# A change to a kernel

A Trainium2 kernel in raw Bass. Each change is traced through the code before it is run; then its result is given, and at the end why.

## The inputs

From the reference program:

~~~python
D_MODEL = 1024
BATCH = 1
SEQ = 512
DEPTH = 2
DEC_BATCH = 8
DEC_SEQ = 4
PAST_LEN = 1024
PAGE_SIZE = 128
N_MIXERS = 2
N_NSA = (DEPTH + 1) // 2
N_ML = DEPTH // 2
NSA_HEADS = 16
NSA_KV_HEADS = 4
NSA_HPG = NSA_HEADS // NSA_KV_HEADS
HEAD_DIM = D_MODEL // NSA_HEADS
CMP_LEN = 32
CMP_STRIDE = 16
CMP_HID = HEAD_DIM
SEL_BLK = 64
SEL_TOPK = 16
WINDOW = 512
Q_BLK = 128
FORCE_BONUS = 1e4
NSA_Q_W = NSA_HEADS * HEAD_DIM
NSA_KV_W = NSA_KV_HEADS * HEAD_DIM
NSA_IN = NSA_Q_W + 6 * NSA_KV_W + 3 * NSA_HEADS
ML_HEADS = 8
ML_DQK = D_MODEL // (2 * ML_HEADS)
ML_DV = D_MODEL // ML_HEADS
ML_CHUNK = 64
ML_QK_W = ML_HEADS * ML_DQK
ML_V_W = ML_HEADS * ML_DV
ML_IN = 2 * ML_QK_W + 2 * ML_V_W + 2 * ML_HEADS
D_FF = 4 * D_MODEL
CONV_W = 3
RMS_EPS = 1e-6
MASK_NEG = -1e30
kernel_name = "nsa_mlstm_hybrid_decode_step"
~~~

The reference program's inputs, by name, type and shape:

~~~text
x_prompt: float32 [1, 512, 1024]
x_sample: float32 [8, 4, 1024]
cache_nsa_kv: float32 [1, 80, 128, 4, 4, 64]
cache_nsa_win: float32 [1, 8, 512, 2, 4, 64]
state_mlstm_C: float32 [1, 8, 8, 128, 64]
state_mlstm_n: float32 [1, 8, 8, 64]
state_mlstm_m: float32 [1, 8, 8]
state_ffn_conv: float32 [2, 8, 2, 8192]
page_table: int32 [8, 8]
norm_g: float32 [2, 4, 1024]
w_nsa_in: float32 [1, 1024, 2608]
w_nsa_out: float32 [1, 1024, 1024]
w_cmp1: float32 [1, 2, 32, 64, 64]
w_cmp2: float32 [1, 2, 64, 64]
cmp_pos: float32 [1, 32, 2, 64]
w_ml_in: float32 [1, 1024, 3088]
b_ml_gate: float32 [1, 2, 8]
ml_head_norm: float32 [1, 1024]
w_ml_out: float32 [1, 1024, 1024]
w_ffn_up: float32 [2, 1024, 8192]
ffn_conv_w: float32 [2, 3, 8192]
ffn_conv_b: float32 [2, 8192]
w_ffn_down: float32 [2, 4096, 1024]
~~~

## The kernel

This version passes the check below. Parts that the changes do not touch are left out, as marked.

~~~python
from contextlib import ExitStack
import concourse.bass as bass
import numpy as np
from concourse import mybir
F32 = mybir.dt.float32
I32 = mybir.dt.int32
ALU = mybir.AluOpType
ACT = mybir.ActivationFunctionType
AX = mybir.AxisListType.X
P = 128
D = 1024
KT = D // P
SEQ = 512
NB, NS = 8, 4
SMP = NB * NS
T = SEQ + SMP
HALF = T // 2
# ... lines 18 to 21 left out
FLOOR = -1e26
# ... lines 23 to 26 left out
NCMP, NCMP_P = 63, 31
# ... lines 28 to 32 left out
RING = 4
# ... lines 34 to 80 left out
class Chain:
    def __init__(self, eng, sem, base=0):
        self.eng, self.sem, self.base, self.k = eng, sem, base, 0
    def link(self, ins):
# ... lines 85 to 92 stand in the diff
M_DN = [M_AO + 8, 0]
M_MG = M_DN[0] + 16
# ... lines 95 to 106 left out
XE_ORDER = ["gains", "d0", "x0", "d1", "x1", "h0", "d2", "h1", "d3", "h2", "d4", "h3", "h4", "rest"]
XE = {name: n + 1 for n, name in enumerate(XE_ORDER)}
RAW = {0: 1, 1: 3, 2: 7, 3: 11, 4: 17}
# ... lines 110 to 115 stand in the diff
def summed(idx, h):
    return 1 + SUM_ORDER.index((idx, h))
W_Q, W_KV, W_AO = 0, 4, 10
# ... lines 119 to 121 left out
FU = 32
FD = 16
DN_RING = (2, 3, 0)
DN_LOADS = (6, 5, 5)
DN_ORDER = [(d, j) for ds in ((0, 1),) for js in ((0, 1, 2), (3, 4, 5, 6)) for d in ds for j in js]
DN_ORDER += [(d, j) for d in range(2, FD) for j in range(7)]
# ... lines 128 to 135 stand in the diff
        return M_AO + 2 * (k - W_AO + 1)
    if W_ML - RING <= k < W_ML:
        return M_DN[0] + (16, 14, 15, 16)[k - W_ML + RING]
# ... lines 139 to 141 left out
def loaded(k):
    skipped = 2 if k >= W_ML + 10 and k % RING < 2 else 0
    return 16 * (k // RING + Q_LOADS + (AO_LOADS - 1 if k >= W_AO else 0) - skipped)
def trunk(nc, A, O, at, n_const):
    ctx = ExitStack()
    with ctx:
# ... lines 148 to 151 left out
        PS = ctx.enter_context(nc.psum_tensor("PS", [P, 8, 512], F32))
        XT = sb("XT", KT * T)[:, :].rearrange("p (k t) -> p k t", k=KT)
        HTF = sb("HT", KT * T)
        HT = HTF[:, :].rearrange("p (k t) -> p k t", k=KT)
        OT = HT
        CONST = sb("CONST", n_const)
        ring = sb("ring", RING * SLOT)
        R = ring[:, :].rearrange("p (s k c) -> p s k c", s=RING, k=KT)
        NG = sb("NG", 64)
# ... lines 161 to 168 left out
        RT = sb("RT", T)
        RR = sb("RR", T)
        PT_I = sb("PT_I", PAGES * NB, I32, 1)
        ARENA = 30900
        arena = sb("arena", ARENA)
        def const(name, dims=None, **kw):
            c, rows, n = at[name]
            ap = CONST[0:rows, c:c + n]
            return ap.rearrange(dims, **kw) if dims else ap
        ident = CONST[:, at["ident"][0]:at["ident"][0] + P]
        def area(start):
            place = [start]
            def take(size, dims=None, rows=P, **kw):
                c = place[0]
                place[0] += size
                assert place[0] <= ARENA, place[0]
                ap = arena[0:rows, c:c + size]
                return ap.rearrange(dims, **kw) if dims else ap
            take.place = place
            return take
# ... lines 189 to 193 left out
        QT = a(KT * T, "p (n t) -> p n t", n=KT)
# ... lines 195 to 203 left out
        CT = a(3 * 512, "p (s g c j) -> p s g c j", s=3, g=4, c=2)
# ... lines 205 to 209 left out
        scratch_at = a.place[0]
# ... lines 211 to 216 left out
        b_ = area(ct_at)
        PB = b_(6 * 512, "p (s c) -> p s c", s=6)
        x_ = area(0)
        XR = x_(5 * D, "p (i c) -> p i c", i=5)
# ... lines 221 to 226 stand in the diff
        f = area(0)
        YT = f(32 * T, "p (k t) -> p k t", k=32)
        U = f(4 * 562, "p (s c) -> p s c", s=4)
# ... lines 230 to 238 left out
        XS = arena[:, ARENA - KT * T:ARENA - KT * T + 12 * HALF].rearrange("p (s k t) -> p s k t", s=3, k=4)
        z0_ = ARENA - KT * T + 12 * HALF
        P1T = [RT[:, 0:HALF], RT[:, HALF:T]]
        Q7T = [RR[:, 0:HALF], RR[:, HALF:T]]
# ... lines 243 to 272 left out
        KTW = [KTS[:, b, :, 0:SEQ] for b in range(2)]
        s_ = area(scratch_at)
        KTB = [s_(2048, "p (g t) -> p g t", g=2) for _ in range(2)]
        SP_ = s_(1664)
        QB = s_(4 * ROWS, "p (b g r) -> p b g r", b=2, g=2)
# ... lines 278 to 284 left out
        QM = m_(4 * T, "p (n t) -> p n t", n=4)
        KM = m_(4 * T, "p (n t) -> p n t", n=4)
# ... lines 287 to 300 left out
        TK = m_(160, "p (i q h) -> p i q h", i=5, q=4)
# ... lines 302 to 318 left out
        s_par, s_wg, s_w1, s_pt = sem("s_par"), sem("s_wg"), sem("s_w1l"), sem("s_pt")
        s_w = [sem(f"s_ring{i}") for i in range(RING)]
        s_cst, s_xp, s_xe = sem("s_cst"), sem("s_xp"), sem("s_xe")
        s_sq, s_ss, s_rt, s_nrm = sem("s_sq"), sem("s_ss"), sem("s_rt"), sem("s_nrm")
        s_sqz, s_sqx = sem("s_sqz"), sem("s_sqx")
        s_dc, s_gth = sem("s_dc"), sem("s_gth")
        s_mm = sem("s_mm")
        s_qe, s_kve, s_ge, s_tk, s_tke = sem("s_qe"), sem("s_kve"), sem("s_ge"), sem("s_tk"), sem("s_tke")
# ... lines 327 to 330 left out
        s_pr, s_ev, s_ac, s_su, s_xs, s_c1, s_cva = (
            sem(n) for n in ("s_pr", "s_ev", "s_ac", "s_su", "s_xs", "s_c1", "s_cva"))
# ... lines 333 to 1587 left out
        def ml_dve(dve, chain):
# ... lines 1589 to 1743 left out
            for u in range(16):
# ... lines 1745 to 1774 left out
                ps = PS[:, 3, 0:2 * W129].rearrange("p (h v) -> p h v", h=2)
# ... lines 1776 to 1874 left out
        def up_blocks(l, g):
            ka, kg = up_slots(l, g)
            c = slice((g % 2) * P, (g % 2) * P + P)
            a_, g_ = R[:, ka % RING], R[:, kg % RING]
            return g_[:, 0:4, c], g_[:, 4:8, c], a_[:, 0:4, c], a_[:, 4:8, c]
# ... lines 1880 to 1885 stand in the diff
            return slice(h * HALF, (h + 1) * HALF)
# ... lines 1887 to 1893 left out
        def halves(ap, n=T):
            return ap.rearrange("p (h c) -> p h c", h=2)
        @block.sync
# ... lines 1897 to 1903 stand in the diff
            sp.dma_start(XR[:, 0, :], A["x_prompt"][0, 0:P, :]).then_inc(s_x, 16)
# ... lines 1905 to 1908 left out
            for n in range(8):
                gp, h = divmod(n, HPG)
                for g2 in range(2):
                    c0, w0 = (n % 2) * P + g2 * HD, ((2 * gp + g2) * HPG + h) * HD
                    sp.dma_start(R[:, n // 2, :, c0:c0 + HD], w_in[:, :, w0:w0 + HD]).then_inc(s_w[n // 2], 16)
            sp.dma_start(WG[:, :, 0:48], w_in[:, :, 2560:2608]).then_inc(s_wg, 16)
            sp.dma_start(PT_I[0:1, :], A["page_table"].rearrange("b p -> (b p)").rearrange("(a n) -> a n", a=1))\
                .then_inc(s_pt, 16)
            sp.dma_start(CONST[:, P:n_const], A["const"][:, P:n_const]).then_inc(s_wg, 16)
            sp.wait_ge(s_xe, XE["rest"])
# ... lines 1919 to 1929 left out
            for k in range(4):
# ... lines 1931 to 1936 left out
                for gp in range(2):
                    for g2 in range(2):
                        sp.dma_start(R[64 * g2:64 * g2 + 64, kk % RING, 4 * gp:4 * gp + 4, :],
                                     w_out_rows[2 * gp + g2, :, :, k * 256:(k + 1) * 256].rearrange("h d c -> d h c"))\
                            .then_inc(s_w[kk % RING], 16)
            for c in range(2):
                sp.dma_start(WG[:, :, 32 * c:32 * c + 8], w_ml[:, :, 3072 + 8 * c:3080 + 8 * c]).then_inc(s_wg, 16)
            def ffn_loads(l):
                sp.wait_ge(s_mm, (M_AO0 + 3, M_MO0 + 1)[l])
# ... lines 1946 to 1950 left out
                for k in range(32):
                    k0 = W_UP[l] + k
                    i, j = divmod(k, 4)
# ... lines 1954 to 1965 stand in the diff
                        .then_inc(s_dw[d % 3], 16)
# ... lines 1967 to 1969 left out
            sp.wait_ge(s_mm, M_DN[1] + 15)
# ... lines 1971 to 1974 left out
            for n, (i, hf) in enumerate(PIECES):
                sp.wait_ge(s_nrm, normed(7, 0) + n + 1)
                c = slice(hf * 512, (hf + 1) * 512)
                dst = yp[i, :, c] if i < 4 else O["y_sample"].rearrange("b s c -> (b s) c")[:, c]
                sp.dma_start(dst, YR[0:TILES[i][1], i, c]).then_inc(s_fo, 16)
            sp.wait_ge(s_fo, 160)
        @block.tensor
        def _(pe):
            mm, tr = nc.tensor.matmul, nc.tensor.transpose
            def arrived(k):
                pe.wait_ge(s_w[k % RING], loaded(k))
# ... lines 1986 to 2061 left out
            def chunk(bank, lhs, src):
                for k in range(KT):
                    for hf in range(2):
                        last = mm(PS[:, bank + hf, 0:HALF], lhs(k), src[:, k, hf * HALF:(hf + 1) * HALF],
# ... lines 2066 to 2085 stand in the diff
                        arrived(W_KV + 2 * pr + s)
                    r0 = (W_KV + 2 * pr) % RING
# ... lines 2088 to 2093 stand in the diff
                                          start=(k == 0), stop=(k == KT - 1))
                            else:
                                for j in range(4):
                                    last = mm(PS[32 * j:32 * j + 32, m % 4, 0:P], HT[:, k, SEQ:T],
                                              R[:, r0 + j // 2, k, (j % 2) * P:(j % 2 + 1) * P],
                                              start=(k == 0), stop=(k == KT - 1))
                        last.then_inc(s_mm, 1)
# ... lines 2101 to 2107 left out
                pe.wait_ge(s_wg, 32)
# ... lines 2109 to 2200 left out
            def ffn(l):
# ... lines 2202 to 2210 left out
                def product(bank, lhs, rhs, first, done, later=None):
                    for k in range(4):
                        if later is not None:
                            later(k)
                        last = mm(PS[:, bank, 0:HALF], lhs[:, k, :], rhs(k), start=(first and k == 0),
                                  stop=(done and k == 3))
                    return last
                b11 = lambda k: HT[:, k, 0:HALF]
                b21 = lambda k: HT[:, 4 + k, 0:HALF]
                b22 = lambda k: HT[:, 4 + k, HALF:T]
                t1 = lambda k: HT[:, k, HALF:T]
# ... lines 2222 to 2248 stand in the diff
                        product(bank(0), a11, b11, True, True).then_inc(s_pr, 1)
                    if g == 0:
                        pe.wait_ge(s_nrm, normed(2 + 4 * l, 0) + 8)
                        product(bank(3), a12, b21, True, True).then_inc(s_pr, 1)
                        product(7, up_blocks(l, 1)[0], b11, True, True).then_inc(s_pr, 1)
                        x_sum(2 + 4 * l, 1, 5, range(KT))
                        if l == 0:
                            state_turns()
                        pe.wait_ge(s_sie, 2 * (l + 1))
                        if l:
                            residual_out()
# ... lines 2260 to 2290 stand in the diff
                        if q in (0, 3, 4):
# ... lines 2292 to 2294 left out
                for d, j in DN_ORDER[l]:
                    halves_apart = l == 0 and d == FD - 1
# ... lines 2297 to 2303 stand in the diff
                        if d < 4:
                            pe.wait_ge(s_y, FU * l + 8 * (kg + 1))
# ... lines 2306 to 2309 left out
                    if j >= 2 and j != 6:
                        pe.wait_ge(s_su, su + (0, 0, 4, 1, 2, 3)[j])
                    lhs = (a11, a12, s4, s3, a21, s2, a22)[j]
# ... lines 2313 to 2319 left out
                    if j == (4 if halves_apart else 6):
                        last.then_inc(s_mm, 1)
# ... lines 2322 to 2385 left out
        def _(act):
            copy = nc.scalar.copy
            def setup():
                def root_sum(i):
# ... lines 2390 to 2395 left out
                    nc.scalar.activation(XS0[1][0:rows, i:i + 1], XS0[0][0:rows, i:i + 1], ACT.Sqrt, bias=eps[0:rows, 0:1],
                                         scale=1.0 / D).then_inc(s_sq, 1)
# ... lines 2398 to 2420 left out
            def root(idx, h, bank):
                act.wait_ge(s_ss, summed(idx, h))
                nc.scalar.activation(RT[:, half(h)], PS[:, bank, 0:HALF], ACT.Sqrt, bias=eps[:, 0:1],
                                     scale=1.0 / D).then_inc(s_rt, 1)
            def out_chunk(idx, m0, h, j):
# ... lines 2426 to 2428 left out
                nc.scalar.activation(ZT[:, m, half(h)], PS[:, out_bank(idx, j), 0:HALF], ACT.Copy,
                                     scale=NG[:, 8 * idx + m:8 * idx + m + 1]).then_inc(s_z, 1)
# ... lines 2431 to 2456 left out
            def state_copies(l):
                act.wait_ge(s_sip, l + 1)
                for g in range(2):
                    copy(UB[:, 32 * g:32 * (g + 1), :].rearrange("p c r -> p (c r)"), PS[:, 1 + g, :]).then_inc(s_sie, 1)
# ... lines 2461 to 2471 left out
            def gained(idx, k, cols):
# ... lines 2473 to 2485 stand in the diff
                        act.wait_ge(s_cm, a_ - 2)
                    act.wait_ge(s_cte, a_)
                    for g2, dst, src in turned(a_, 4 + a_ % 2):
                        last = copy(dst, src)
                    last.then_inc(s_cte, 1)
                act.wait_ge(s_mm, M_GATE + 1)
                for h in range(2):
                    nc.scalar.activation(GR[:, half(h)], PS[64 * h:64 * h + 48, 0, 0:HALF], ACT.Sigmoid).then_inc(s_ge, 1)
            def ffn(l):
                cw = CW[:, :].rearrange("p (l j c) -> p l j c", l=2, j=3)
                cb = CB[:, :].rearrange("p (l c) -> p l c", l=2)
                def newest(g):
# ... lines 2498 to 2504 stand in the diff
                        nc.scalar.activation(CV[:, 2 * (g % 2) + ag, :], U[:, 2 * (g % 2) + ag, 2:562], ACT.Identity,
                                             bias=cb[:, l, n:n + 1], scale=cw[:, l, 2, n:n + 1]).then_inc(s_c1, 1)
                def gelu(g):
                    act.wait_ge(s_cvd, 2 * (FU * l + g) + 1)
                    nc.scalar.activation(CV[:, 2 * (g % 2), :], CV[:, 2 * (g % 2), :], ACT.Gelu_apprx_tanh)\
                        .then_inc(s_gel, 1)
                for g in range(FU):
                    u = FU * l + g
                    if g:
# ... lines 2514 to 2520 stand in the diff
                newest(FU - 1)
                gelu(FU - 1)
                for cp in range(4):
                    c = 4 * l + cp
# ... lines 2525 to 2531 stand in the diff
                            nc.scalar.activation(SQ[:, 2 * c2:2 * c2 + 2, :], ZT[:, 2 * c2:2 * c2 + 2, :], ACT.Square)\
# ... lines 2533 to 2536 left out
                        if l:
                            for part in range(3):
                                act.wait_ge(s_sop, part + 2)
                                w = 512 if part < 2 else P
                                copy(SO[1][:, 512 * part:512 * part + w], PS[:, 4, 0:w]).then_inc(s_soe, 1)
# ... lines 2542 to 2545 left out
                    for j, done, dst in copied:
                        act.wait_ge(s_dp, 6 * c + done)
                        copy(dst, PS[:, (7 * cp + j) % 8, 0:HALF]).then_inc(s_da, 1)
# ... lines 2549 to 2579 left out
        def _(dve):
            v = nc.vector
            chain = Chain(dve, s_dc)
            def setup():
# ... lines 2584 to 2593 left out
                def scaled_tile(i):
                    t0, rows = TILES[i]
                    for hf in range(2):
                        dve.wait_ge(s_xp, NORMAL[i] + hf + 1)
                        ps = PS[:, 4 * (i % 2) + 2 + hf, :].rearrange("p (k t) -> p k t", k=4)
                        last = v.tensor_tensor(HT[:, 4 * hf:4 * hf + 4, t0:t0 + rows], ps,
                                               NG[:, 4 * hf:4 * hf + 4].unsqueeze(2).to_broadcast([P, 4, rows]), ALU.mult)
                    last.then_inc(s_xe, 1)
                dve.wait_ge(s_xp, 1)
                v.tensor_copy(NG[:, :], PS[:, 7, 0:64]).then_inc(s_xe, 1)
# ... lines 2604 to 2607 left out
                dve.wait_ge(s_xe, XE["gains"])
                scaled_tile(0)
                diagonal(2)
                scaled_tile(1)
                diagonal(3)
# ... lines 2613 to 2618 stand in the diff
                dve.wait_ge(s_xp, 22)
                v.tensor_copy(HN[:, :], PS[:, 3, 0:8])
                v.tensor_copy(POS[:, :], PS[:, 3, 8:40])
                v.tensor_copy(CW[:, :], PS[:, 7, 0:384])
                v.tensor_copy(CB[:, :], PS[:, 7, 384:512]).then_inc(s_xe, 1)
# ... lines 2624 to 2644 left out
            def joined_runs(idx, cols, plain=()):
                runs = ((0, 2), (2, 4), (4, 6), (6, 7), (7, 8))
                def join(n):
                    a_, b_ = runs[n]
# ... lines 2649 to 2683 left out
            def before_ml():
                joined_gained(3, half(0))
                inverse(3, 1, half(1))
                inverse(4, 0, half(0))
                scaled(4, 0)
# ... lines 2689 to 2695 stand in the diff
                        dve.wait_ge(s_mm, M_KV + m + 1)
                        if i < 4:
# ... lines 2698 to 2714 left out
            def rows_copy(a_):
# ... lines 2716 to 2720 left out
                for g2, dst, src in turned(a_, 4 + a_ % 2):
                    last = v.tensor_copy(dst, src)
                last.then_inc(s_cte, 1)
            tt, add, sub = v.tensor_tensor, ALU.add, ALU.subtract
            def weight_sums(l, g, part):
# ... lines 2726 to 2732 stand in the diff
                    else:
                        for k in up_slots(l, g):
                            dve.wait_ge(s_w[k % RING], loaded(k))
# ... lines 2736 to 2742 stand in the diff
                    dve.wait_ge(s_su, n + 2)
                    tt(s2, a21, a11, sub).then_inc(s_su, 1)
                    dve.wait_ge(s_su, n + 3)
                    tt(s4, a12, s2, sub).then_inc(s_su, 1)
            def token_sums(l):
                b11, b12, b21, b22 = HT[:, 0:4, 0:HALF], HT[:, 0:4, HALF:T], HT[:, 4:8, 0:HALF], HT[:, 4:8, HALF:T]
                x = 2 + 4 * l
                for k in (0, 2):
                    scaled(x, 1, range(k, k + 2))
                    dve.wait_ge(s_nrm, normed(x, 1) + k + 2)
# ... lines 2753 to 2761 stand in the diff
                h1, h2 = YT[:, 8 * kg:8 * kg + 4, :], YT[:, 8 * kg + 4:8 * kg + 8, :]
                n = 16 * l + 4 * kg
                tt(YS3[kg], h2[:, :, HALF:T], h1[:, :, HALF:T], sub).then_inc(s_ys, 1)
                tt(h1[:, :, HALF:T], h1[:, :, HALF:T], h1[:, :, 0:HALF], sub).then_inc(s_ys, 1)
                dve.wait_ge(s_ys, n + 2)
                tt(YS2[kg], h2[:, :, HALF:T], h1[:, :, HALF:T], sub).then_inc(s_ys, 1)
                dve.wait_ge(s_ys, n + 3)
                for k0, ap in YS4[kg]:
                    k1 = k0 + ap.shape[1]
                    last = tt(ap, h2[:, k0:k1, 0:HALF], YS2[kg][:, k0:k1, :], sub)
                last.then_inc(s_ys, 1)
            def ffn(l):
                cw = CW[:, :].rearrange("p (l j c) -> p l j c", l=2, j=3)
                rest = HALF - SMP
                def second_half(dst, a_, b_):
                    tt(dst[:, 2 + HALF:2 + SEQ], a_[:, 0:rest], b_[:, 0:rest], add)
                    part = lambda ap: ap[:, rest:HALF].rearrange("p (b s) -> p b s", b=NB)
# ... lines 2779 to 2806 stand in the diff
                    for tap in (1, 0):
                        for ag in range(2):
                            n = g + 32 * ag
                            c = CV[:, 2 * (g % 2) + ag, :]
                            if tap:
                                dve.wait_ge(s_c1, 2 * u + ag + 1)
                            else:
                                dve.wait_ge(s_cva, 2 * u + ag + 1)
                            v.scalar_tensor_tensor(out=c, in0=U[:, 2 * (g % 2) + ag, tap:tap + 560],
# ... lines 2816 to 2848 left out
                def pair_out(cp):
                    c = 4 * l + cp
                    p1, q7, q5 = P1T[0], Q7T[0], P1T[1]
                    ps = lambda j: PS[:, (7 * cp + j) % 8, 0:HALF]
# ... lines 2853 to 2868 left out
                def last_pair(h):
                    c, p1, q7 = 3, P1T[1], Q7T[1]
                    ps = lambda j: PS[:, (7 * 3 + j) % 8, 0:HALF]
# ... lines 2872 to 2934 left out
        def _(pool):
# ... lines 2936 to 2975 left out
            def ffn(l):
# ... lines 2977 to 2981 left out
                pool.wait_ge(s_nrm, normed(2 + 4 * l, 1) + 8)
                nc.gpsimd.memset(U[:, :, 0:2], 0.0).then_inc(s_ubw, 1)
                pool.wait_ge(s_ubw, l + 1)
                pool.wait_ge(s_sie, 2 * (l + 1))
                for g in range(FU):
                    k = FU * l + g
                    for ag in range(2):
                        n = g + 32 * ag
                        if g >= 2:
                            pool.wait_ge(s_cvd, 2 * (k - 1))
                        g_.tensor_copy(U[:, 2 * (g % 2) + ag, 514:562].rearrange("p (b s) -> p b s", b=NB)[:, :, 0:2],
                                       UB[:, n, :].rearrange("p (b r) -> p b r", b=NB)).then_inc(s_pad, 1)
# ... lines 2994 to 3000 stand in the diff
                pool.wait_ge(s_soe, (3, 16)[l])
# ... lines 3002 to 3023 left out
def kernel(**inputs):
# ... lines 3025 to 3031 left out
    O = {name: nc.dram_tensor(f"out_{name}", shape, F32, kind="ExternalOutput").ap() for name, shape in OUTPUTS}
# ... lines 3033 to 3035 left out
~~~

## The check

Each version is built for the chip and then run in the instruction-level simulator with its race detector on. The run must end, and the outputs must be finite and agree with the reference within bounds. A version can fail by a data race, a semaphore race, a deadlock, NaN or inf, wrong values, a read of memory that it has not written, or a refusal by the build. The simulator fills memory that was never written with NaN and refuses most reads of bytes that still belong to an earlier tile.

## Change 1, to the kernel above

~~~diff
--- before.py
+++ after.py
@@ -85,8 +85,7 @@
         self.k += 1
         ins.then_inc(self.sem, 1)
         self.eng.wait_ge(self.sem, self.base + self.k)
-M_Q = 0
-M_KV = M_Q + 8
+M_KV = 0
 M_GATE = M_KV + 15
 M_AO0 = M_GATE + 1
 M_AO = M_AO0 + 8
@@ -110,6 +109,18 @@
 NORMAL = {0: 5, 1: 9, 2: 13, 3: 15, 4: 19}
 XQ_ORDER = ["q0", "r0", "q1", "r1", "k00", "q2", "r2", "k10", "q3", "r3", "q4", "r4", "k20", "k21", "k30", "k31", "k40"]
 XQ = {name: n + 1 for n, name in enumerate(XQ_ORDER)}
+Q_GROUPS = 4
+Q_PRODUCTS = [(0, 1), (0, 2), (1, 1), (1, 2)]
+Q_PRODUCTS += [(g, j) for g in range(Q_GROUPS) for j in (1, 2, 5, 3, 6, 7, 4) if g >= 2 or j > 2]
+Q_BANKS = (0, 1, 4, 5, 2, 3, 6, 7)
+QP = {gj: n + 1 for n, gj in enumerate(Q_PRODUCTS)}
+QB_OF = {gj: Q_BANKS[n % 8] for n, gj in enumerate(Q_PRODUCTS)}
+QA = {gj: n + 1 for n, gj in enumerate([(0, 1), (1, 1), (0, 5), (1, 5), (2, 1), (2, 5), (3, 1), (3, 5)])}
+QV_ORDER = [(0, "c11"), (1, "c11")]
+QV_ORDER += [(g, x) for g in range(Q_GROUPS) for x in ("c11", "u2", "u4", "c12", "u3", "c22", "c21") if g >= 2 or x != "c11"]
+QV = {gx: n + 1 for n, gx in enumerate(QV_ORDER)}
+PR0, EV0, AC0, SU0, XB0 = ([n, n] for n in (7 * Q_GROUPS, 7 * Q_GROUPS, 2 * Q_GROUPS, 4 * Q_GROUPS, 4))
+Q_READER = {2: "c11", 3: "c12", 4: "c21", 6: "u2", 7: "u3"}
 PIECES = [(i, hf) for hf in range(2) for i in range(5)]
 def normed(idx, h):
     return 8 * NRM_ORDER.index((idx, h))
@@ -128,8 +139,6 @@
 DN_ORDER = [DN_ORDER, DN_ORDER[:-7] + [(FD - 1, j) for j in (0, 1, 3, 5, 6, 2, 4)]][::-1]
 Q_LOADS, AO_LOADS = 4, 4
 def freed(k):
-    if k < W_KV:
-        return M_Q + 2 * (k + 1)
     if k < W_AO:
         return M_KV + 5 * ((k - W_KV) // 2 + 1)
     if k < W_UP[0]:
@@ -221,6 +230,11 @@
         XD = x_(5 * P, "p (i c) -> p i c", i=5)
         XJ = x_(D)
         XS0 = [RT[:, 8 * q:8 * q + 5] for q in range(3)]
+        QTS = [arena[:, c:c + 4 * HALF].rearrange("p (k t) -> p k t", k=4) for c in range(0, 16 * HALF, 4 * HALF)]
+        x_ = area(scratch_at)
+        QWS = [x_(1536, "p (s k c) -> p s k c", s=3, k=4) for _ in range(2)]
+        QU3, QU4 = x_(HALF), x_(HALF)
+        QP1, QP5 = [RT[:, 0:HALF], RT[:, HALF:T]], [RR[:, 0:HALF], RR[:, HALF:T]]
         x_ = area(12000)
         RNG, RHN, RPOS = x_(128), x_(128), x_(256)
         RCW, RCB = x_(384, "p (i c) -> p i c", i=3), x_(128)
@@ -1880,6 +1894,9 @@
         def down_blocks(d):
             w = R[:, DN_RING[d % 3]]
             return w[:, 0:4, 0:P], w[:, 4:8, 0:P], w[:, 0:4, P:256], w[:, 4:8, P:256]
+        def slot_blocks(r):
+            w = R[:, r]
+            return w[:, 0:4, 0:P], w[:, 4:8, 0:P], w[:, 0:4, P:256], w[:, 4:8, P:256]
         def down_loaded(l, d):
             return 16 * (d // 3 + 1 + l * DN_LOADS[d % 3])
         def half(h):
@@ -1897,7 +1914,9 @@
         def _(sp):
             def slot(k, src):
                 r = k % RING
-                if k >= RING:
+                if k < W_KV + RING:
+                    sp.wait_ge(s_pr, QP[k - W_KV, 4])
+                else:
                     sp.wait_ge(s_mm, freed(k - RING))
                 sp.dma_start(R[:, r], src).then_inc(s_w[r], 16)
             sp.dma_start(CONST[:, 0:P], A["const"][:, 0:P]).then_inc(s_x, 16)
@@ -1954,12 +1973,12 @@
                     if i == 0:
                         sp.wait_ge(s_mm, (M_AO, M_MO)[l] + 2 * (j + 1))
                     else:
-                        sp.wait_ge(s_pr, 7 * (FU * l + 4 * (i - 1) + (2, 2, 4, 4)[j]))
+                        sp.wait_ge(s_pr, PR0[l] + 7 * (FU * l + 4 * (i - 1) + (2, 2, 4, 4)[j]))
                     col = i * 512 + (j // 2) * 256 + (j % 2) * FF
                     sp.dma_start(R[:, k0 % RING], w_up[l][:, :, col:col + 256]).then_inc(s_w[k0 % RING], 16)
                 for d in range(FD):
                     if d < 3:
-                        sp.wait_ge(s_pr, 7 * (FU * l + (30, 30, 32)[d]))
+                        sp.wait_ge(s_pr, PR0[l] + 7 * (FU * l + (30, 30, 32)[d]))
                     else:
                         sp.wait_ge(s_mm, M_DN[l] + d - 2)
                     sp.dma_start(R[:, DN_RING[d % 3]], w_dn[l][d % 4, :, :, (d // 4) * 256:(d // 4 + 1) * 256])\
@@ -2066,20 +2085,36 @@
                                   start=(k == 0), stop=(k == KT - 1))
                 return last
             def project():
-                for n in range(8):
-                    gp, h = divmod(n, 4)
-                    if n % 2 == 0:
-                        arrived(n // 2)
-                    if n == 0:
+                for n, (g, j) in enumerate(Q_PRODUCTS):
+                    bank = Q_BANKS[n % 8]
+                    a11, a12, a21, a22 = slot_blocks(g)
+                    s2, s3, s4 = (QWS[g % 2][:, q] for q in range(3))
+                    b11, b21, b22 = HT[:, 0:4, 0:HALF], HT[:, 4:8, 0:HALF], HT[:, 4:8, HALF:T]
+                    t1, t2, t3, t4 = QTS
+                    lhs, rhs = {1: (a11, b11), 2: (a12, b21), 3: (s4, b22), 4: (a22, t4), 5: (a21, t1), 6: (s2, t2),
+                                7: (s3, t3)}[j]
+                    if j == 1:
+                        arrived(g)
+                    if n < 4:
                         pe.wait_ge(s_xe, XE["h4"])
-                    elif n < 4:
+                        pe.wait_ge(s_sq, XQ[("k20", "k21", "k30", "k31")[n]])
+                    elif n < 8:
                         pe.wait_ge(s_xe, XE["rest"])
-                    if n < 4:
-                        pe.wait_ge(s_sq, XQ["k21" if n == 0 else "k40"])
+                        pe.wait_ge(s_sq, XQ["k40"])
                     else:
-                        pe.wait_ge(s_qe, n - 3)
-                    chunk(2 * (n % 4), lambda k: R[:, n // 2, k, (n % 2) * P:(n % 2 + 1) * P], HT).then_inc(s_mm, 1)
-                pe.wait_ge(s_qe, 8)
+                        g0, j0 = Q_PRODUCTS[n - 8]
+                        if j0 in (1, 5):
+                            pe.wait_ge(s_ac, QA[g0, j0])
+                        else:
+                            pe.wait_ge(s_ev, QV[g0, Q_READER[j0]])
+                    if j >= 3:
+                        pe.wait_ge(s_su, 4 * g + {3: 4, 4: 2, 5: 2, 6: 3, 7: 1}[j])
+                    if j in (4, 5, 6, 7):
+                        pe.wait_ge(s_xs, {5: 1, 6: 2, 7: 3, 4: 4}[j])
+                    for k in range(4):
+                        last = mm(PS[:, bank, 0:HALF], lhs[:, k, :], rhs[:, k, :], start=(k == 0), stop=(k == 3))
+                    last.then_inc(s_pr, 1)
+                pe.wait_ge(s_ev, QV[3, "c12"])
                 m = 0
                 for pr in range(3):
                     for s in range(2):
@@ -2088,6 +2123,8 @@
                     for i, (t0, rows) in enumerate(TILES):
                         if m >= 4:
                             pe.wait_ge(s_kve, m - 3)
+                        elif m == 3:
+                            pe.wait_ge(s_qe, 8)
                         for k in range(KT):
                             if i < 4:
                                 last = mm(PS[0:rows, m % 4, :], HT[:, k, t0:t0 + rows], R[:, r0:r0 + 2, k, :],
@@ -2222,27 +2259,27 @@
                 t2, t3, t4 = (lambda k: XS[:, 0, k, :]), (lambda k: XS[:, 1, k, :]), (lambda k: XS[:, 2, k, :])
                 def first_sums(l, blocks, su, bank):
                     a21, s4, s2, s3, a22 = blocks
-                    steps = ((2, a21, t1, su + 2, s_xs, 5 * l + 1), (6, s4, b22, su + 4, s_nrm, normed(2 + 4 * l, 1) + 8),
-                             (4, s2, t2, su + 3, s_xs, 5 * l + 3), (1, s3, t3, su + 1, s_xs, 5 * l + 4),
-                             (5, a22, t4, su + 4, s_xs, 5 * l + 5))
+                    steps = ((2, a21, t1, su + 2, s_xs, XB0[l] + 5 * l + 1), (6, s4, b22, su + 4, s_nrm, normed(2 + 4 * l, 1) + 8),
+                             (4, s2, t2, su + 3, s_xs, XB0[l] + 5 * l + 3), (1, s3, t3, su + 1, s_xs, XB0[l] + 5 * l + 4),
+                             (5, a22, t4, su + 4, s_xs, XB0[l] + 5 * l + 5))
                     for n, (j, lhs, rhs, sums, tokens, count) in enumerate(steps):
                         pe.wait_ge(s_su, sums)
                         pe.wait_ge(tokens, count)
                         if l:
                             pe.wait_ge(s_soe, 9 + n)
-                        later = (lambda k: pe.wait_ge(s_xs, 5 * l + 2) if k == 2 else None) if j == 2 else None
+                        later = (lambda k: pe.wait_ge(s_xs, XB0[l] + 5 * l + 2) if k == 2 else None) if j == 2 else None
                         product(bank(j), lhs, rhs, True, True, later).then_inc(s_pr, 1)
                 for g in range(FU):
                     u = FU * l + g
                     bank = lambda j: (7 * g + j) % 8
                     a11, a12, a21, a22 = up_blocks(l, g)
                     s2, s3, s4 = (WS[g % 2][:, q] for q in range(3))
-                    su = 4 * (u + FD * l)
+                    su = SU0[l] + 4 * (u + FD * l)
                     if g % 2 == 0:
                         for k in up_slots(l, g):
                             arrived(k)
                     if g >= 2:
-                        pe.wait_ge(s_ev, 7 * (u - 2) + 7)
+                        pe.wait_ge(s_ev, EV0[l] + 7 * (u - 2) + 7)
                     elif g == 0:
                         pe.wait_ge(s_nrm, normed(2 + 4 * l, 0) + 4)
                     if g != 1:
@@ -2260,31 +2297,31 @@
                         first_sums(l, (a21, s4, s2, s3, a22), su, bank)
                         continue
                     pe.wait_ge(s_su, su + 1)
-                    pe.wait_ge(s_ac, 3 * (u - 1) + 1)
+                    pe.wait_ge(s_ac, AC0[l] + 3 * (u - 1) + 1)
                     product(bank(1), s3, t3, True, True).then_inc(s_pr, 1)
                     pe.wait_ge(s_su, su + 2)
-                    pe.wait_ge(s_ac, 3 * (u - 1) + (3 if g == 1 else 2))
+                    pe.wait_ge(s_ac, AC0[l] + 3 * (u - 1) + (3 if g == 1 else 2))
                     product(bank(2), a21, t1, True, True).then_inc(s_pr, 1)
-                    pe.wait_ge(s_ac, 3 * (u - 1) + 3)
+                    pe.wait_ge(s_ac, AC0[l] + 3 * (u - 1) + 3)
                     product(bank(3), a12, b21, True, True).then_inc(s_pr, 1)
                     pe.wait_ge(s_su, su + 3)
-                    pe.wait_ge(s_ev, 7 * (u - 1) + 1)
+                    pe.wait_ge(s_ev, EV0[l] + 7 * (u - 1) + 1)
                     product(bank(4), s2, t2, True, True).then_inc(s_pr, 1)
-                    pe.wait_ge(s_ev, 7 * (u - 1) + 2)
+                    pe.wait_ge(s_ev, EV0[l] + 7 * (u - 1) + 2)
                     product(bank(5), a22, t4, True, True).then_inc(s_pr, 1)
                     pe.wait_ge(s_su, su + 4)
-                    pe.wait_ge(s_ev, 7 * (u - 1) + 6)
+                    pe.wait_ge(s_ev, EV0[l] + 7 * (u - 1) + 6)
                     product(bank(6), s4, b22, True, True).then_inc(s_pr, 1)
                 def bank_free(cp, j):
                     u = FU * (l + 1)
                     if cp == 0 and j == 0:
-                        pe.wait_ge(s_ev, 7 * (u - 1))
+                        pe.wait_ge(s_ev, EV0[l] + 7 * (u - 1))
                     elif cp == 0 and j <= 3:
-                        pe.wait_ge(s_ac, 3 * (u - 1) + j)
+                        pe.wait_ge(s_ac, AC0[l] + 3 * (u - 1) + j)
                     elif cp == 0:
-                        pe.wait_ge(s_ev, 7 * (u - 1) + (1, 2, 6)[j - 4])
+                        pe.wait_ge(s_ev, EV0[l] + 7 * (u - 1) + (1, 2, 6)[j - 4])
                     elif cp == 1 and j == 0:
-                        pe.wait_ge(s_ev, 7 * u)
+                        pe.wait_ge(s_ev, EV0[l] + 7 * u)
                     else:
                         c, q = divmod(7 * cp + j - 8, 7)
                         c += 4 * l
@@ -2297,7 +2334,7 @@
                     cp, kg = divmod(d, 4)
                     a11, a12, a21, a22 = down_blocks(d)
                     s2, s3, s4 = (WS[d % 2][:, q] for q in range(3))
-                    su = 4 * (FU + d + (FU + FD) * l)
+                    su = SU0[l] + 4 * (FU + d + (FU + FD) * l)
                     ys = 16 * l + 4 * kg
                     if j == 0:
                         pe.wait_ge(s_dw[d % 3], down_loaded(l, d))
@@ -2473,13 +2510,30 @@
                 return nc.scalar.activation(ZT[:, k, cols], ZT[:, k, cols], ACT.Copy,
                                             scale=NG[:, 8 * idx + k:8 * idx + k + 1])
             def project():
-                for n in range(8):
-                    act.wait_ge(s_mm, M_Q + n + 1)
-                    if n == 0:
-                        act.wait_ge(s_xe, XE["rest"])
-                        act.wait_ge(s_wg, 32)
-                    nc.scalar.activation(halves(QT[:, n, :]), PS[:, 2 * (n % 4):2 * (n % 4) + 2, 0:HALF], ACT.Copy,
-                                         scale=const("qscale")[:, n:n + 1]).then_inc(s_qe, 1)
+                def first(g):
+                    if g >= 2:
+                        act.wait_ge(s_ev, QV[g - 2, "c21"])
+                    act.wait_ge(s_pr, QP[g, 1])
+                    copy(QP1[g % 2], PS[:, QB_OF[g, 1], 0:HALF]).then_inc(s_ac, 1)
+                def fifth(g):
+                    act.wait_ge(s_pr, QP[g, 5])
+                    copy(QP5[g % 2], PS[:, QB_OF[g, 5], 0:HALF]).then_inc(s_ac, 1)
+                def sloped(g):
+                    act.wait_ge(s_ev, QV[g, "c21"])
+                    for n in (2 * g, 2 * g + 1):
+                        nc.scalar.activation(QT[:, n, :], QT[:, n, :], ACT.Copy, scale=const("qscale")[:, n:n + 1])\
+                            .then_inc(s_qe, 1)
+                first(0)
+                first(1)
+                fifth(0)
+                act.wait_ge(s_wg, 32)
+                sloped(0)
+                fifth(1)
+                sloped(1)
+                for g in (2, 3):
+                    first(g)
+                    fifth(g)
+                    sloped(g)
                 for a_ in range(1, 8, 2):
                     act.wait_ge(s_ctp, a_ + 1)
                     if a_ >= 3:
@@ -2498,7 +2552,7 @@
                     u = FU * l + g
                     for ag in range(2):
                         n = g + 32 * ag
-                        act.wait_ge(s_ev, 7 * u + 6 + ag)
+                        act.wait_ge(s_ev, EV0[l] + 7 * u + 6 + ag)
                         act.wait_ge(s_pad, 2 * u + ag + 1)
                         if g >= 2:
                             act.wait_ge(s_y, u - 1)
@@ -2514,7 +2568,7 @@
                         newest(g - 1)
                     order = ((0, 1, P1T), (1, 2, Q7T), (2, 3, Q5T)) if g else ((0, 1, P1T), (2, 4, Q5T), (1, 7, Q7T))
                     for j, done, dst in order:
-                        act.wait_ge(s_pr, 7 * u + done)
+                        act.wait_ge(s_pr, PR0[l] + 7 * u + done)
                         copy(dst[g % 2], PS[:, (7 * g + j) % 8, 0:HALF]).then_inc(s_ac, 1)
                     if g:
                         gelu(g - 1)
@@ -2525,7 +2579,7 @@
                     if cp:
                         act.wait_ge(s_de, 7 * c)
                     else:
-                        act.wait_ge(s_ev, 7 * FU * (l + 1))
+                        act.wait_ge(s_ev, EV0[l] + 7 * FU * (l + 1))
                     if cp == 3:
                         act.wait_ge(s_mm, M_DN[l] + 13)
                         for c2 in range(3):
@@ -2613,6 +2667,7 @@
                 scaled_tile(2)
                 diagonal(4)
                 scaled_tile(3)
+                query_sums(0, 0)
                 dve.wait_ge(s_xp, NORMAL[4] + 2)
                 v.tensor_tensor(HT[:, :, SEQ:T], PS[:, 2, 256:512].rearrange("p (k t) -> p k t", k=8),
                                 NG[:, 0:8].unsqueeze(2).to_broadcast([P, 8, SMP]), ALU.mult).then_inc(s_xe, 1)
@@ -2689,7 +2744,65 @@
                 joined_gained(3, half(1))
                 inverse(4, 1, half(1))
                 scaled(4, 1)
+            def query_sums(g, part):
+                a11, a12, a21, a22 = slot_blocks(g)
+                s2, s3, s4 = (QWS[g % 2][:, q] for q in range(3))
+                if part == 0:
+                    dve.wait_ge(s_w[g], loaded(g))
+                    if g >= 2:
+                        dve.wait_ge(s_pr, QP[g - 2, 4])
+                    v.tensor_tensor(s3, a11, a21, ALU.subtract).then_inc(s_su, 1)
+                    v.tensor_tensor(a21, a21, a22, ALU.add).then_inc(s_su, 1)
+                else:
+                    dve.wait_ge(s_su, 4 * g + 2)
+                    v.tensor_tensor(s2, a21, a11, ALU.subtract).then_inc(s_su, 1)
+                    dve.wait_ge(s_su, 4 * g + 3)
+                    v.tensor_tensor(s4, a12, s2, ALU.subtract).then_inc(s_su, 1)
+            def query_tokens(n):
+                b11, b12, b21, b22 = HT[:, 0:4, 0:HALF], HT[:, 0:4, HALF:T], HT[:, 4:8, 0:HALF], HT[:, 4:8, HALF:T]
+                t1, t2, t3, t4 = QTS
+                out, a_, b_ = ((t1, b12, b11), (t2, b22, t1), (t3, b22, b12), (t4, b21, t2))[n]
+                if n == 0:
+                    dve.wait_ge(s_xe, XE["h4"])
+                elif n in (1, 3):
+                    dve.wait_ge(s_xs, (n + 1) // 2)
+                v.tensor_tensor(out, a_, b_, ALU.subtract).then_inc(s_xs, 1)
+            def query_adds(g, names):
+                p1, p5 = QP1[g % 2], QP5[g % 2]
+                ps = lambda j: PS[:, QB_OF[g, j], 0:HALF]
+                q1, q2 = QT[:, 2 * g, :], QT[:, 2 * g + 1, :]
+                for x in names:
+                    out, a_, j = {"c11": (q1[:, 0:HALF], p1, 2), "u2": (p1, p1, 6), "u4": (QU4, p1, None),
+                                  "c12": (q1[:, HALF:T], QU4, 3), "u3": (QU3, p1, 7), "c22": (q2[:, HALF:T], QU3, None),
+                                  "c21": (q2[:, 0:HALF], QU3, 4)}[x]
+                    if x == "c11":
+                        dve.wait_ge(s_ac, QA[g, 1])
+                    elif x == "u4":
+                        dve.wait_ge(s_ac, QA[g, 5])
+                    if j is not None:
+                        dve.wait_ge(s_pr, QP[g, j])
+                    if x in ("u4", "u3"):
+                        dve.wait_ge(s_ev, QV[g, "u2"])
+                    elif x == "c12":
+                        dve.wait_ge(s_ev, QV[g, "u4"])
+                    elif x in ("c22", "c21"):
+                        dve.wait_ge(s_ev, QV[g, "u3"])
+                    v.tensor_tensor(out, a_, p5 if j is None else ps(j), ALU.add).then_inc(s_ev, 1)
             def project():
+                query_tokens(0)
+                query_sums(0, 1)
+                query_adds(0, ["c11"])
+                query_tokens(1)
+                query_tokens(2)
+                query_adds(1, ["c11"])
+                query_tokens(3)
+                for g in range(Q_GROUPS):
+                    if g >= 2:
+                        query_adds(g, ["c11"])
+                    if g + 1 < Q_GROUPS:
+                        for part in range(2):
+                            query_sums(g + 1, part)
+                    query_adds(g, ["u2", "u4", "c12", "u3", "c22", "c21"])
                 m = 0
                 for pr in range(3):
                     for i, (t0, rows) in enumerate(TILES):
@@ -2726,7 +2839,7 @@
                 blocks = up_blocks(l, g) if g < FU else down_blocks(g - FU)
                 a11, a12, a21, a22 = blocks
                 s2, s3, s4 = (WS[g % 2][:, q] for q in range(3))
-                n = 4 * (g + (FU + FD) * l)
+                n = SU0[l] + 4 * (g + (FU + FD) * l)
                 if part == 0:
                     if g >= FU:
                         dve.wait_ge(s_dw[(g - FU) % 3], down_loaded(l, g - FU))
@@ -2736,7 +2849,7 @@
                     if FU + 2 <= g:
                         dve.wait_ge(s_mm, M_DN[l] + g - FU - 1)
                     elif g >= 2:
-                        dve.wait_ge(s_pr, 7 * (FU * l + g - 1))
+                        dve.wait_ge(s_pr, PR0[l] + 7 * (FU * l + g - 1))
                     tt(s3, a11, a21, sub).then_inc(s_su, 1)
                     tt(a21, a21, a22, add).then_inc(s_su, 1)
                 else:
@@ -2753,9 +2866,9 @@
                     tt(b12[:, k:k + 2], b12[:, k:k + 2], b11[:, k:k + 2], sub).then_inc(s_xs, 1)
                 scaled(x, 1, range(4, 8))
                 dve.wait_ge(s_nrm, normed(x, 1) + 8)
-                dve.wait_ge(s_xs, 5 * l + 2)
+                dve.wait_ge(s_xs, XB0[l] + 5 * l + 2)
                 tt(XS[:, 0], b22, b12, sub).then_inc(s_xs, 1)
-                dve.wait_ge(s_xs, 5 * l + 3)
+                dve.wait_ge(s_xs, XB0[l] + 5 * l + 3)
                 tt(XS[:, 1], XS[:, 0], b11, sub).then_inc(s_xs, 1)
                 tt(XS[:, 2], b21, XS[:, 0], sub).then_inc(s_xs, 1)
             def hidden_sums(l, kg):
@@ -2779,28 +2892,28 @@
                     return tt(dst[:, 514:562].rearrange("p (b s) -> p b s", b=NB)[:, :, 2:6], part(a_), part(b_), add)
                 def middle(g):
                     u = FU * l + g
-                    dve.wait_ge(s_pr, 7 * u + (4 if g else 2))
-                    dve.wait_ge(s_ac, 3 * u + 1)
+                    dve.wait_ge(s_pr, PR0[l] + 7 * u + (4 if g else 2))
+                    dve.wait_ge(s_ac, AC0[l] + 3 * u + 1)
                     if g >= 2:
                         dve.wait_ge(s_ul, 2 * (u - 1))
                     tt(U[:, 2 * (g % 2) + 1, 2:2 + HALF], P1T[g % 2], PS[:, (7 * g + 3) % 8, 0:HALF], add)                        .then_inc(s_ev, 1)
                 def inner(g):
                     u = FU * l + g
                     p1, q7, q5 = P1T[g % 2], Q7T[g % 2], Q5T[g % 2]
-                    dve.wait_ge(s_pr, 7 * u + (5 if g else 6))
+                    dve.wait_ge(s_pr, PR0[l] + 7 * u + (5 if g else 6))
                     tt(p1, p1, PS[:, (7 * g + 4) % 8, 0:HALF], add).then_inc(s_ev, 1)
-                    dve.wait_ge(s_ev, 7 * u + 2)
-                    dve.wait_ge(s_ac, 3 * u + 3)
+                    dve.wait_ge(s_ev, EV0[l] + 7 * u + 2)
+                    dve.wait_ge(s_ac, AC0[l] + 3 * u + 3)
                     tt(q7, q7, p1, add).then_inc(s_ev, 1)
                     tt(p1, p1, q5, add).then_inc(s_ev, 1)
-                    dve.wait_ge(s_ev, 7 * u + 3)
+                    dve.wait_ge(s_ev, EV0[l] + 7 * u + 3)
                     second_half(U[:, 2 * (g % 2), :], q7, q5).then_inc(s_ev, 1)
                 def late(g):
                     u = FU * l + g
-                    dve.wait_ge(s_pr, 7 * u + (6 if g else 8))
-                    dve.wait_ge(s_ev, 7 * u + 4)
+                    dve.wait_ge(s_pr, PR0[l] + 7 * u + (6 if g else 8))
+                    dve.wait_ge(s_ev, EV0[l] + 7 * u + 4)
                     tt(U[:, 2 * (g % 2), 2:2 + HALF], Q7T[g % 2], PS[:, (7 * g + 5) % 8, 0:HALF], add).then_inc(s_ev, 1)
-                    dve.wait_ge(s_pr, 7 * u + 7)
+                    dve.wait_ge(s_pr, PR0[l] + 7 * u + 7)
                     second_half(U[:, 2 * (g % 2) + 1, :], P1T[g % 2], PS[:, (7 * g + 6) % 8, 0:HALF]).then_inc(s_ev, 1)
                 def convolved(g):
                     u = FU * l + g
@@ -2994,7 +3107,7 @@
                     for ag in range(2):
                         n = g + 32 * ag
                         u = U[:, 2 * (g % 2) + ag, :]
-                        pool.wait_ge(s_ev, 7 * k + 6 + ag)
+                        pool.wait_ge(s_ev, EV0[l] + 7 * k + 6 + ag)
                         g_.tensor_copy(ULS[:, n, :].rearrange("p (b r) -> p b r", b=NB),
                                        u[:, 514:562].rearrange("p (b s) -> p b s", b=NB)[:, :, 4:6])
                         g_.tensor_copy(ULP[:, n, :], u[:, 512:514]).then_inc(s_ul, 1)
~~~

### Trace

1. Hunks in order.
- `M_Q` goes and `M_KV = 0`, so every s_mm constant drops by 8.
- New tables: `Q_PRODUCTS`, `Q_BANKS`, `QP`, `QA`, `QV`, `Q_READER`, and bases 28, 28, 8, 16, 4.
- `freed` loses its first branch.
- New buffers: QTS (arena 0..4352), QWS/QU3/QU4 (from `scratch_at`), QP1/QP5 (RT/RR).
- `slot_blocks` is added. `slot` waits on s_pr for k < 8.
- FFN and down waits on s_pr, s_ev, s_ac, s_su, s_xs get bases.
- PE, ACT and DVE `project` are rewritten, and `query_sums(0, 0)` enters DVE `setup`.

2. Do the seven products give the query projection? c11 = P1+P2. u2 = P1+P6, where s2 = a21+a22−a11 and t2 = b22−b12+b11. u4 = u2+P5 and c12 = u4+P3, with s4 = a12−s2 against b22. u3 = u2+P7 and c22 = u3+P5. c21 = u3+P4, with t4 = b21−t2, so the sign is absorbed by an add. This is Winograd's form. `slot_blocks` gives a12 = k 4..7 of the first 128 columns and a21 = k 0..3 of the second, matching rows 2g and 2g+1 of QT. The algebra holds.

3. Do the tables match emission? QP: (0,1)1, (0,2)2, (1,1)3, (1,2)4, (0,5)5, (0,3)6, (0,6)7, (0,7)8, (0,4)9, (1,5)10 … (1,4)14, (2,1)15 … (2,4)21, (3,1)22 … (3,4)28. ACT emits first 0, first 1, fifth 0, fifth 1, then first/fifth for 2 and 3, which is QA with total 8. DVE emits c11(0), c11(1), six adds for g=0, six for g=1, seven each for g=2 and g=3. That is `QV_ORDER`, total 28. s_su gains 16 and s_xs gains 4. All five bases equal these totals.

4. PSUM reuse. n=0..3 use banks 0, 1, 4, 5 after k20, k21, k30, k31. Could tile 4's raw transpose sit in one of these? Its lines are left out; its normal half is in bank 2, and the old n=0 used banks 0 and 1 after k21 alone. Banks 2, 3, 6, 7 wait for "rest" and k40, covering the DVE reads of PS 2, 3 and 7. n=8 (bank 0) waits QA[0,1]; n=9 waits c11(0); n=12 waits QA[0,5]; n=16 waits c21(0) through `Q_READER[4]`; n=27 (bank 5, previously (2,7)) waits u3(2). Each wait names the sole reader.

5. Handoff to KV. Banks 0..3 last hold (3,3), (3,6), (2,4), (3,1). `QV[3, "c12"]` comes after c12, u2 and c21(2), and c11(3) had waited for ACT's copy of (3,1). Banks 4..7 come later, behind `s_qe` 8 at m == 3, which implies c21(3) and fifth(3). No bank is left open.

6. DVE same-engine dependencies, since the DRAIN does not order a read after a write (Trainium skill, VectorE page). u4 and u3 wait for u2; c12 waits for u4; c22 and c21 wait for u3. s2 waits su 4g+2 and s4 waits 4g+3. t2 waits s_xs 1 and t4 waits 2. `query_tokens(0)` waits h4 for HT. Every such read has its wait.

7. PE operands: j=7 needs su 1, j=5 needs 2, j=6 needs 3, j=3 needs 4, and tokens 5:1, 6:2, 7:3, 4:4. These match the emission. `a21` is overwritten in the slot by an add. Does PE read the old value anywhere? Only j=5 uses a21, after su 4g+2. QWS is reused at g=2 after `QP[0,4]` = 9, the last product of group 0; at g=3 after 14.

8. Ring. `slot(4)` waits s_pr 9, `slot(7)` waits 28. `slot(8)` takes `freed(4)` = 5 and the later load at `W_AO` = 10 takes `freed(6)` = 10, the ends of KV pairs 0 and 1 under the new `M_KV`. The DVE reads of slot g precede its su increments, which PE awaited. The query loads are issued before sync waits for "rest", so the setup call's wait for s_w[0] ≥ 64 can be met.

9. Hang test. PE's first four need no new DVE sums. DVE then does t1, s2/s4, c11(0), t2, t3, c11(1) (s_pr 4, QA[1,1]), t4. n=8 needs t4 and QA[0,1]; both arrive. DVE u4(1) needs QA[1,5], behind ACT's `sloped(0)`, which needs c21(0), already done, and s_wg 32, from loads issued early. c11(2) needs QA[2,1], behind `sloped(1)` needing c21(1), earlier on DVE. c11(3) is alike with c21(2). n=25 needs c12(2), which needs at most s_pr 19. There is no cycle.

10. Buffers. QTS overlies XR. Its first write follows h4, after PE's transposes and the roots of tile 4. RT overlies XS0: `first(0)` writes after s_pr 1, which follows h4 and thus d4. `first(2)` waits c21(0), so p1 and p5 are free. QU3/QU4 are rewritten by u3 and u4 after DVE's wait for that group's u2, which covers the previous group's reads of them.

11. Does QTS overlap QT, or QWS something still live? The start of area `a`, `scratch_at` and the gathers' targets are left out. The removed ACT wait for "rest" before writing QT fits QT lying on the setup blocks near 12000 rather than at 0, but does not prove it. DVE now writes QT after its own wait s_xp 22, so that removed wait is replaced. The early QWS write also depends on `scratch_at`. This stays undecided.

12. ACT's `sloped` scales QT in place after c21(g), which follows every write to both rows; s_qe reaches 8. Each add has at most one PSUM input. `query_sums` is defined after `setup` in the same function; the printed lines do not show the call, and it resolves if setup runs after the definitions.

13. Bases in the FFN: every printed wait on s_pr, s_ev, s_ac, s_su, s_xs in PE, ACT, DVE, Pool and sync carries its base, for example `s_ev` 28+7u+6+ag for Pool. In `weight_sums`, n itself is shifted, so `n + 2` and `n + 3` follow.

14. Forecast: no printed line leads to a failure. The riskiest new access is DVE's write of QTS over XR, ordered after PE's reads of XR by `dve.wait_ge(s_xp, NORMAL[4] + 2)`; the residual risk is an unseen arena overlap, which would be a data race.

Verdict before the run: it passes the check (chance of passing: 80 in 100).

### Result

The version passed the check. It also gave the right result on a Trainium2 chip.

## Why change 1 passed

A near version failed with a data race:

~~~text
RaceCondition: Single-core race (core 0)
WRITE(ring) without proper synchronization with prior op READ(ring) which is DVE instruction #1160, but this WRITE is only synchronized with DVE instructions through #1158. The current op is SDMA packets on HWDGE queue of SP (qSPDynamicHW) engines 0,1,2,3,4,5,6,7,8,9,10,11,12,13,14,15 (#283 on engine 0).
Prior Instruction I-15619 : DVE TensorTensor out=[dt.float32@ring_set+4096:[[8192, 128], [256, 4], [1, 128]]] in=[dt.float32@ring_set+4096:[[8192, 128], [256, 4], [1, 128]], dt.float32@ring_set+5120:[[8192, 128], [256, 4], [1, 128]]] op=AluOpType.add  update:S[s_su]++1
[cut]
~~~

From that version to this one (the hunks that bear on the fault; 7 others are left out):

~~~diff
--- before.py
+++ after.py
@@ -2273,5 +2269,5 @@
                             pe.wait_ge(s_soe, 9 + n)
                         later = (lambda k: pe.wait_ge(s_xs, XB0[l] + 5 * l + 2) if k == 2 else None) if j == 2 else None
-                        product(bank(j), lhs, rhs, True, True, later).then_inc(s_pr, PR0[l] + 1)
+                        product(bank(j), lhs, rhs, True, True, later).then_inc(s_pr, 1)
                 for g in range(FU):
                     u = FU * l + g
@@ -2288,9 +2284,9 @@
                         pe.wait_ge(s_nrm, normed(2 + 4 * l, 0) + 4)
                     if g != 1:
-                        product(bank(0), a11, b11, True, True).then_inc(s_pr, PR0[l] + 1)
+                        product(bank(0), a11, b11, True, True).then_inc(s_pr, 1)
                     if g == 0:
                         pe.wait_ge(s_nrm, normed(2 + 4 * l, 0) + 8)
-                        product(bank(3), a12, b21, True, True).then_inc(s_pr, PR0[l] + 1)
-                        product(7, up_blocks(l, 1)[0], b11, True, True).then_inc(s_pr, PR0[l] + 1)
+                        product(bank(3), a12, b21, True, True).then_inc(s_pr, 1)
+                        product(7, up_blocks(l, 1)[0], b11, True, True).then_inc(s_pr, 1)
                         x_sum(2 + 4 * l, 1, 5, range(KT))
                         if l == 0:
@@ -2303,18 +2299,18 @@
                     pe.wait_ge(s_su, su + 1)
                     pe.wait_ge(s_ac, AC0[l] + 3 * (u - 1) + 1)
-                    product(bank(1), s3, t3, True, True).then_inc(s_pr, PR0[l] + 1)
+                    product(bank(1), s3, t3, True, True).then_inc(s_pr, 1)
                     pe.wait_ge(s_su, su + 2)
                     pe.wait_ge(s_ac, AC0[l] + 3 * (u - 1) + (3 if g == 1 else 2))
-                    product(bank(2), a21, t1, True, True).then_inc(s_pr, PR0[l] + 1)
+                    product(bank(2), a21, t1, True, True).then_inc(s_pr, 1)
                     pe.wait_ge(s_ac, AC0[l] + 3 * (u - 1) + 3)
-                    product(bank(3), a12, b21, True, True).then_inc(s_pr, PR0[l] + 1)
+                    product(bank(3), a12, b21, True, True).then_inc(s_pr, 1)
                     pe.wait_ge(s_su, su + 3)
                     pe.wait_ge(s_ev, EV0[l] + 7 * (u - 1) + 1)
-                    product(bank(4), s2, t2, True, True).then_inc(s_pr, PR0[l] + 1)
+                    product(bank(4), s2, t2, True, True).then_inc(s_pr, 1)
                     pe.wait_ge(s_ev, EV0[l] + 7 * (u - 1) + 2)
-                    product(bank(5), a22, t4, True, True).then_inc(s_pr, PR0[l] + 1)
+                    product(bank(5), a22, t4, True, True).then_inc(s_pr, 1)
                     pe.wait_ge(s_su, su + 4)
                     pe.wait_ge(s_ev, EV0[l] + 7 * (u - 1) + 6)
-                    product(bank(6), s4, b22, True, True).then_inc(s_pr, PR0[l] + 1)
+                    product(bank(6), s4, b22, True, True).then_inc(s_pr, 1)
                 def bank_free(cp, j):
                     u = FU * (l + 1)
~~~

The change puts query products on semaphores that the FFN already counts, `s_pr` among them. The code decides the case: a base added to a wait must equal what was counted before, and each later increment must stay 1. `Q_PRODUCTS` has 28 entries, each ending in `last.then_inc(s_pr, 1)`, and `PR0` is 28.

The guard for second-round ring loads is `sp.wait_ge(s_pr, PR0[l] + 7 * (FU * l + 4 * (i - 1) + (2, 2, 4, 4)[j]))`. For `l = 0`, `i = 1` it asks 42 or 56. Value 42 is 28 plus 14 products (8 issued in group 0, 6 in group 1). The last of them waits `su + 4`, so the DVE sums on both groups' blocks have finished.

The near version wrote `.then_inc(s_pr, PR0[l] + 1)`, a step of 29. After one FFN product the count was 57, past both 42 and 56. The message shows an SP-queue write to `ring` unordered with a DVE add. Its operands start at 4096 and 5120, the layout of `up_blocks` a21 and a22 in slot 2, not of `slot_blocks`, whose a21 starts 128 columns in. So the add is the FFN's `tt(a21, a21, a22, add)`. The overwriting load is not named; it is likely a second-round one. With steps of 1, the wait covers the add.

The trace in hindsight. The forecast was right. Steps 3 and 13 decided it together: the totals 28, 28, 8, 16 and 4 recount correctly, and the printed FFN waits carry those bases. The trace did not trace a second-round FFN load back to the DVE sums, which is likely the pair the near version broke. Step 11 left the arena overlap open because `scratch_at` is not printed, and step 4 rested on left-out lines for the last tile's raw transpose; the pass settles both for the simulator, and the correct chip output shows no harm there. Step 12's doubt about where `query_sums` is defined is settled too: the build went through.

To carry over. When earlier work is added to a semaphore that later code counts, check that the base in each wait equals the added total and that the later increments keep their old step; then follow one buffer-reuse wait back to the last reader it must cover.
